# A change to a kernel

A Trainium2 kernel in raw Bass. Each change is traced through the code before it is run; then its result is given, and at the end why.

## The inputs

From the reference program:

~~~python
D_MODEL = 1024
BATCH = 1
SEQ = 256
DEPTH = 2
CHUNK = 64
N_A_LAYERS = DEPTH // 2
N_B_LAYERS = DEPTH - N_A_LAYERS
EPS = 1e-6
MA_HEADS = 8
MA_QK = 64
MA_V = D_MODEL // MA_HEADS
MA_CONV = 4
MA_QK_COLS = 2 * MA_HEADS * MA_QK
MA_PROJ = MA_QK_COLS + 2 * D_MODEL + 2 * MA_HEADS
SB_HEADS = 16
SB_DIM = D_MODEL // SB_HEADS
SB_BLOCK = 128
PEER_HEADS = 8
PEER_NKEYS = 128
PEER_EXPERTS = PEER_NKEYS * PEER_NKEYS
PEER_QDIM = 256
PEER_TOPK = 16
PEER_BLOCK = 128
PLE_DIM = 256
N_MIXERS = 2
D_FF = 2816
FFN_HALF = 0.5
MLA_HEADS = 16
MLA_Q_RANK = 512
MLA_KV_RANK = 256
MLA_NOPE = 64
MLA_ROPE = 32
MLA_V = 64
ROPE_THETA = 10000.0
FOX_HEADS = 16
FOX_HEAD_DIM = 64
Q_BLOCK = 128
N_MLA_LAYERS = (DEPTH + N_MIXERS - 1) // N_MIXERS
N_FOX_LAYERS = DEPTH // N_MIXERS
_drawn_inputs = setup_inputs
def setup_inputs(seed=0):
    out = dict(first_inputs(seed))
    for name, value in second_inputs(seed + 1).items():
        if name != "x":
            out[name + "_2"] = value
    return out
def setup_inputs(seed=0):
    import zlib
    import numpy as np
    out = dict(_drawn_inputs(seed))
    spreads = {}
    factors = {'ada_b': 3.315,
     'norm_mix_g': 6.409,
     'norm_ffn_g': 4.495,
     'ma_hnorm_g': 7.991,
     'kv_ada_b': 8.0,
     'kv_norm_g': 8.0,
     'k_norm_g': 8.0,
     'sb_q_norm_g': 8.0,
     'mla_g_q_lat_2': 3.612,
     'mla_g_qn_2': 3.76,
     'mla_g_kn_2': 3.477,
     'fox_g_qn_2': 3.949,
     'fox_g_kn_2': 3.056,
     'g_ple_2': 5.648}
    for name, (base, spread) in spreads.items():
        noise = np.random.default_rng([zlib.crc32(name.encode()), seed]).standard_normal(out[name].shape)
        drawn = base * np.exp(spread * noise) if base else spread * noise
        out[name] = __import__('jax').numpy.asarray(drawn.astype(out[name].dtype))
    for name, factor in factors.items():
        out[name] = (out[name] * factor).astype(out[name].dtype)
    return out
~~~

## The kernel

This version passes the check below. Parts that the changes do not touch are left out, as marked.

~~~python
import math
from contextlib import ExitStack
import numpy as np
import concourse.bass as bass
from concourse import mybir
F32 = mybir.dt.float32
F32R = mybir.dt.float32r
I32 = mybir.dt.int32
U32 = mybir.dt.uint32
ALU = mybir.AluOpType
ACT = mybir.ActivationFunctionType
AX = mybir.AxisListType
P = 128
S = 256
NT = S // P
D = 1024
KD = D // P
# ... lines 18 to 40 left out
def build(nc, d):
    ctx = ExitStack()
    with ctx:
# ... lines 44 to 53 left out
        MOD = sb("mod", [P, 6 * D])
# ... lines 55 to 64 left out
        groups_sum = sb("groups_sum", [P, P])
# ... lines 66 to 68 left out
        after = sb("after", [P, P])
# ... lines 70 to 96 left out
        PS = ctx.enter_context(nc.psum_tensor("ps", [P, 8, TW], F32))
# ... lines 98 to 108 left out
        PARTIAL = part(14464, 2, TW)
        CHUNKS = 28
        SUMS = 97
# ... lines 112 to 116 left out
        STAGES = []
        def stage(kind, **kw):
            kw["kind"] = kind
            kw["n"] = len(STAGES)
            STAGES.append(kw)
# ... lines 122 to 142 left out
        def model_prep(gain, soft=True, row=False):
            prep((lambda t: X[:, t, :], KD, gain, 0, 0), soft=soft, row=row)
        def model_norm(gain, shift=None, scale=None, ada=()):
            norm(lambda t: X[:, t, :], D, gain, shift, scale, ada=ada)
        def mod(i):
            return MOD[:, i * D:(i + 1) * D]
        def copy_to(dst, width=TW):
# ... lines 150 to 153 left out
        def ffn(name, gain, soft=True):
            model_prep(gain, soft=soft, row=True)
            stage("ffn", weights=name, soft=True)
        model_norm("norm_mix_g0", mod(0), mod(1), ada=(2, 3, 0, 1))
        m_qk, m_conv = part(0, 8, S), part(2048, 8, S)
# ... lines 159 to 161 left out
        stage("linearT", weights="ma_w_qk", tiles=2, dst=m_qk, soft=True)
        stage("mixer_in", soft=True, ada=(4, 5, 6, 7), sources=[("ma_w_g", n) for n in range(2)] +
              [("ma_w_vo", n) for n in range(16)])
        STAGES[-2]["ahead"] = STAGES[-1]
        STAGES[-1]["split_before"] = 2
        stage("mlstm", ada=(8, 9, 10, 11, 12, 13, 14, 15))
# ... lines 168 to 175 stand in the diff
        stage("weave", loads=loads * NT, gain=len(gains))
        gains.append(("norm_ffn_g1", D))
        def embed(i):
            model_prep(f"g_ple{i}")
            e_g, e_p = part(0, NT, D), part(2048, NT, 256)
            e_pT = part(2560, 2, S, of=AR), part(3072, 2, S, of=AR)
            linear(f"ple_gate{i}", KD, 2, TW, lambda t, j: ("sigmoid", e_g[:, t, j * TW:(j + 1) * TW]),
                   fetch=(f"p{i}", e_p, e_pT, i + 1), root=0, soft=True)
            linear(f"ple_proj{i}", 2, 2, TW,
                   lambda t, j: ("residual", X[:, t, j * TW:(j + 1) * TW], e_g[:, t, j * TW:(j + 1) * TW]),
                   soft=True, x=e_pT, of=STAGES[-1])
# ... lines 187 to 221 left out
        inputs_loaded = sem("inputs_loaded")
# ... lines 223 to 231 left out
        unit_used = sem("unit_used")
# ... lines 233 to 251 left out
        SEM = {n: sem(n) for n in names}
# ... lines 253 to 261 left out
        def own_counts(st):
# ... lines 263 to 278 left out
                n = (4 if isinstance(st["dst"], tuple) else 2) * st["tiles"]
                c = dict(bank_ready=3 * st["tiles"], turned_taken0=n, turned_taken1=n)
            elif k == "mixer_in":
                c = dict(gates_in=1, log_in=1, log_out=1, scan_ready=1, rowsT_ready=1, rows_taken=1, floor_ready=1,
                         conv_ready=8, bank_ready=4, bank_free0=4, bank_free1=4)
# ... lines 284 to 301 left out
            elif k == "queries":
                c = dict(bank_ready=12, turned_taken0=16, turned_taken1=8, query_low=8, sub_hi=1, sub_lo=1, scored=4,
                         score_out0=1, score_out1=1, score_out2=1, top_shifted=2, top_exp=2, picked=2)
# ... lines 305 to 318 left out
        for st in STAGES:
# ... lines 320 to 323 left out
            st["units"] = {"linear": st.get("tiles", 0) * st.get("kc", 0) // 2,
                           "linearT": st.get("tiles", 0) * KD // 2, "mixer_in": 18, "queries": 16,
                           "ffn": 3 * FB, "mla_in": 14, "fox_in": 25}.get(st["kind"], 0)
# ... lines 327 to 331 left out
        for st, after_ in zip(STAGES, STAGES[1:] + [{}]):
# ... lines 333 to 335 left out
        for n, st in enumerate(STAGES):
# ... lines 337 to 354 left out
            if st["kind"] == "attend":
                st["ahead"] = STAGES[n + 1]
                STAGES[n + 1]["split_before"] = EARLY
                STAGES[n + 1]["chunks"] = st
            st["pairs"] = [(4, 5), (6, 7), (2, 3)] if n and STAGES[n - 1]["kind"] == "prep" and not STAGES[n - 1]["bank0"] \
                else [(0, 1), (2, 3), (4, 5)]
        groups = [0]
        for st in STAGES[1:]:
            groups.append(groups[-1] + (not st.get("soft")))
        def at(st, name, n=0):
# ... lines 365 to 372 stand in the diff
        def loaded(r):
            return row_loaded[r % ROWS], 16 * (r // ROWS + 1)
        PACE = [0, 1, 2, 3, 4, 6, 7, 9, 10, 12, 13, 14, 15, 16, 17, 18, 20, 22, 24, 26, 28, 30, 31, 33, 34, 35, 36, 37,
                38, 40, 41, 43, 44, 45, 46, 47]
        def interleaved(gather, chain, last):
# ... lines 378 to 388 left out
                        while done < len(PACE) and PACE[done] <= w % 2 * TICKS + k:
                            next(running_chain)
                            done += 1
# ... lines 392 to 397 stand in the diff
        def leave(eng, st):
            if st["n"] + 1 == len(STAGES) or not STAGES[st["n"] + 1].get("soft"):
                eng.drain().then_inc(stage_done, 1)
# ... lines 401 to 481 left out
        m_cw = part(R0 + 8 * S + 64 + 12 * P, 8, 4)
# ... lines 483 to 516 left out
        def used(pos, turn=0):
            return RING + pos + 1 + turn * RING
        def split_hi(act, st, q, turn=0):
            if isinstance(q, int) and q < st.get("split_before", 0):
                return
            upper_part(act, st, q, turn)
# ... lines 523 to 527 left out
        def upper_part(act, st, q, turn=0):
# ... lines 529 to 532 left out
        def split_lo(dve, st, q, turn=0):
# ... lines 534 to 536 left out
        def lower_part(eng, e, st, q, turn=0):
# ... lines 538 to 543 left out
        def _(sp):
            def load(st, n, pos, turn):
                sp.wait_ge(unit_used, turn * RING + pos + 1)
                src = d[st["weights"]][n] if isinstance(n, int) else \
                    d[st["weights"]][bass.ds(n, 1)].rearrange("a p n -> (a p) n")
                sp.dma_start(W[:, pos % RING, 0:st["floats"]], src).then_inc(w_loaded[pos % RING], 16)
            def load_chunk(st, n, u):
                pos, c = chunk_at(st, n, u), st["ada"][n]
                if pos == RING:
                    sp.dma_start(X[:, :, :], d["x"]).then_inc(x_loaded, 16)
                if pos >= RING:
                    sp.wait_ge(unit_used, pos + 1)
                sp.dma_start(W[:, pos % RING, :], d["ada_w0"][4 * c + u] if c < 12 else d["ada_w1"][4 * (c - 12) + u]
                             ).then_inc(w_loaded[pos % RING], 16)
            for st in STAGES:
# ... lines 559 to 564 stand in the diff
                        for q in range(RING):
                            load(st, i * RING + q, pos + q, i)
                for q in range(turns * RING, units):
                    if st.get("sources"):
                        name, n = st["sources"][q]
                        pos = unit_at(st, q)
                        sp.wait_ge(unit_used, pos + 1)
                        sp.dma_start(W[:, pos % RING, 0:st["floats"]], d[name][n]
                                     ).then_inc(w_loaded[pos % RING], 16)
                        if st["kind"] == "mixer_in" and q < 16 and q % 2:
                            load_chunk(st, q // 4, q % 4 - 1)
                            load_chunk(st, q // 4, q % 4)
                    else:
                        load(st, q, pos + q, 0)
                for n, (name, idx, floats) in enumerate(st.get("loads", ())):
# ... lines 580 to 586 stand in the diff
            sp.dma_start(d["out"], X[:, :, :]).then_inc(stored, 16)
            sp.wait_ge(stored, 16)
        @block.gpsimd
        def _(pool):
# ... lines 591 to 596 left out
            pool.memset(groups_sum[:, :], 0.0)
# ... lines 598 to 660 left out
            def queries(st):
                def lower_query(n):
                    pool.wait_ge(SEM["turned_taken0"], at(st, "turned_taken0", n + 1))
# ... lines 664 to 700 left out
        def _(pe):
            mm, tr = nc.tensor.matmul, nc.tensor.transpose
            pe.wait_ge(consts_ready, 1)
            pe.drain().then_inc(unit_used, RING)
# ... lines 705 to 712 left out
            def moving(st, q, turn, lhs, kc, width, halves, free):
                per = kc // 2
                for u in range(per):
# ... lines 716 to 719 left out
                    for t in range(halves):
# ... lines 721 to 726 left out
                        if t == halves - 1:
                            ins.then_inc(unit_used, 1)
                        elif u == per - 1:
                            ins.then_inc(SEM["bank_ready"], 1)
            def chunks_ready(st, n):
                if st.get("chunks"):
                    pairs = st["chunks"]["kind"] == "attend"
                    pe.wait_ge(SEM["chunk_lo"], at(st["chunks"], "chunk_lo", n // 2 if pairs else n))
# ... lines 735 to 740 left out
            def prep(st):
# ... lines 742 to 747 left out
                for p in st["parts"]:
                    for c in range(p["chunks"]):
                        if st["woven"]:
                            pe.wait_ge(SEM["x_ready"], 3 * NT + c // (KD // 2))
                        elif st["soft"] and st["of_x"]:
                            pe.wait_ge(SEM["x_added"], at(st, "x_added") - (2 if c < KD // 2 else 0))
# ... lines 754 to 763 left out
            def linear(st):
# ... lines 765 to 776 left out
                            for t in range(NT):
                                ins = tr(PS[:, 0, k * S + t * P:k * S + (t + 1) * P], given[:, t, k * P:(k + 1) * P], ident[:, :])
                        ins.then_inc(SEM["side_turned"], 1)
                if st["of"]:
# ... lines 781 to 790 stand in the diff
                pos = chunk_at(st, n, u)
                pe.wait_ge(w_loaded[pos % RING], (pos // RING + 1) * 16)
                w = W[:, pos % RING, :].rearrange("p (k n) -> p k n", n=TW)
                for k in range(2):
                    kk = 2 * u + k
                    g = kk % 4
                    ins = mm(PS[32 * g:32 * g + 32, bank, :], ccol[:, kk:kk + 1].to_broadcast([P, 32]), w[:, k, :],
# ... lines 798 to 809 stand in the diff
                    if st["n"] == 0 and n == 0:
                        pe.wait_ge(SEM["cond_ready"], 1)
                    products(st, n)
                    if st["n"] == 0 and n == 1:
                        pe.wait_ge(bias_loaded, 16 * 6)
                    if n:
                        whole(st, n - 1)
                if st["ada"]:
                    whole(st, len(st["ada"]) - 1)
            def linearT(st):
                input_turned(st)
                for j in range(st["tiles"]):
                    for u in range(KD // 2):
                        w = [x.rearrange("p (k n) -> p k n", n=TW) for x in unit_of(st, j * KD // 2 + u)]
                        for b in range(4):
# ... lines 825 to 835 left out
                            if b == 3:
                                ins.then_inc(unit_used, 1)
                            elif u == KD // 2 - 1:
                                ins.then_inc(SEM["bank_ready"], 1)
            def mixer_in(st):
                before = STAGES[st["n"] - 1]
                def between_units(q):
                    if q and q % 4 == 0:
                        whole(st, q // 4 - 1)
                    if q < 16 and q % 2:
# ... lines 846 to 848 left out
                        elif q % 4 == 1:
                            pe.wait_ge(SEM["parts_ready"], at(st, "parts_ready", q // 4))
                        product(st, q // 4, q % 4 - 1, 6)
                        product(st, q // 4, q % 4, 6)
                for n in range(2):
                    pe.wait_ge(SEM[f"turned_taken{n}"], at(before, f"turned_taken{n}", 1))
                for g in range(2):
# ... lines 856 to 860 left out
                    ins.then_inc(unit_used, 1)
                    between_units(g)
                for j in range(4):
# ... lines 864 to 873 left out
                    for u in range(4):
                        q = 2 + 4 * j + u
                        w = [x.rearrange("p (k n) -> p k n", n=TW) for x in unit_of(st, q)]
                        for t in range(NT):
# ... lines 878 to 883 left out
                            if t == 1:
                                ins.then_inc(unit_used, 1)
# ... lines 886 to 902 left out
            def block_of(st, u0, kc, xt, pair, free=None, chunks=None):
                for u in range(kc // 2):
# ... lines 905 to 907 left out
                    for t in range(NT):
# ... lines 909 to 914 left out
                        if t == 1:
                            ins.then_inc(unit_used, 1)
                        elif u == kc // 2 - 1:
                            ins.then_inc(SEM["bank_ready"], 1)
            def half_heads(st, u0, part_, pair, chunks=None):
                for i in range(2):
# ... lines 921 to 924 left out
                    for t in range(NT):
# ... lines 926 to 930 left out
                        if t == 1:
                            ins.then_inc(unit_used, 1)
# ... lines 933 to 961 left out
            def fox_in(st):
# ... lines 963 to 971 left out
                ins.then_inc(unit_used, 1)
# ... lines 973 to 1027 left out
            def queries(st):
                def bank_clear(n):
# ... lines 1030 to 1033 left out
                    elif n >= 14:
                        pe.wait_ge(SEM["turned_taken0"], at(st, "turned_taken0", n - 5))
# ... lines 1036 to 1043 left out
                for q in range(16):
                    j, u = divmod(q, 4)
                    w = [x.rearrange("p (k n) -> p k n", n=TW) for x in unit_of(st, q)]
                    for b in range(4):
# ... lines 1048 to 1050 left out
                        for k in range(2):
                            for m, (a, c) in enumerate(PASSES):
                                ins = mm(PS[:, QUERY_BANK[n], 0:S], w[c][:, k, b * P:(b + 1) * P], XT[a][:, 2 * u + k, :],
                                         start=u + k + m == 0, stop=u == 3 and k == 1 and m == 2)
                        if b == 3:
                            ins.then_inc(unit_used, 1)
                        elif u == 3:
                            ins.then_inc(SEM["bank_ready"], 1)
                    if q == 8:
# ... lines 1060 to 1075 stand in the diff
                    if w == 0 and k == 4:
                        pe.wait_ge(gains_loaded, 16 * (len(column_gains) + 10))
                        for n, x in enumerate((mod(1), KVMOD[:, D:2 * D], mod(0), KVMOD[:, 0:D])):
                            for k_ in range(KD):
                                tr(PS[:, 3, 128 + KD * n + k_:129 + KD * n + k_], x[0:1, k_ * P:(k_ + 1) * P], ident[0:1, 0:1])
# ... lines 1081 to 1103 left out
                def chain(t):
                    turns, cols, units = 14 * t, 12 * t, st["unit0"] + len(st["loads"]) // NT * t
# ... lines 1106 to 1115 left out
                    def column(x=w_xT):
# ... lines 1117 to 1120 left out
                        for u in range(4):
                            pe.wait_ge(w_loaded[units % RING], (units // RING + 1) * 16)
# ... lines 1123 to 1125 left out
                            ins.then_inc(unit_used, 1)
# ... lines 1127 to 1218 left out
                    pe.wait_ge(w_loaded[units % RING], (units // RING + 1) * 16)
                    for b in range(16):
                        ins = mm(PS[:, 3 + b // 4, b % 4 * P:(b % 4 + 1) * P], w_queryT[:, b, :],
                                 W[:, units % RING, b % 2 * PK:(b % 2 + 1) * PK], start=True, stop=True)
                        if b % 4 == 3:
                            ins.then_inc(unit_used if b == 15 else SEM["key_scores"], 1)
# ... lines 1225 to 1228 left out
            def scores(st, g):
                if g >= 2:
                    pe.wait_ge(SEM["scores_taken"], at(st, "scores_taken", g - 1))
# ... lines 1232 to 1238 left out
            def attend(st):
# ... lines 1240 to 1251 left out
                def values(g):
# ... lines 1253 to 1255 left out
                    if g == 0:
                        pe.wait_ge(SEM["scores_taken"], at(st, "scores_taken", 3))
# ... lines 1258 to 1285 left out
                pe.wait_ge(SEM["scores_taken"], at(st, "scores_taken", 4))
# ... lines 1287 to 1295 left out
            def ffn(st):
                def gate_up(q, f, turn, lap):
                    for a in range(2):
                        w = [x.rearrange("p (k n) -> p k n", n=P) for x in unit_of(st, q + a, turn)]
                        bank = 2 * (f % 2) + a
# ... lines 1301 to 1331 left out
                for half in range(2):
# ... lines 1333 to 1336 left out
                    ins.then_inc(unit_used if half else SEM["first_half"], 1)
# ... lines 1338 to 1346 left out
        def _(act):
# ... lines 1348 to 1361 left out
            act.dma_start(bias8[0:MH, :], d["ma_b_if"]).then_inc(inputs_loaded, 16)
            act.dma_start(bias16[:, :], d["fox_b_f"]).then_inc(inputs_loaded, 16)
            act.dma_start(m_cw, d["conv_w"]).then_inc(inputs_loaded, 16)
# ... lines 1365 to 1371 left out
            def ahead(st):
# ... lines 1373 to 1395 left out
            def roots_spread(st, bank):
                if st["row_of"]:
                    act.wait_ge(SEM["rs_spread"], at(st["row_of"], "rs_spread", 1))
                    f(rs_row[:, :], PS[:, bank, 0:S], ACT.Copy).then_inc(SEM["row_ready"], 1)
            def linear(st):
# ... lines 1401 to 1405 left out
                for j in range(st["tiles"]):
# ... lines 1407 to 1414 left out
                    for t in range(NT):
                        what, dst, *_ = st["out"](t, j)
                        if what in ("sigmoid", "copy by ACT") or (what == "copy" and t == 0):
                            if t == 0:
                                act.wait_ge(SEM["bank_ready"], at(st, "bank_ready", j + 1))
                            else:
                                act.wait_ge(unit_used, used(st["unit0"] + (j + 1) * per - 1))
# ... lines 1422 to 1434 left out
            def linearT(st):
# ... lines 1436 to 1438 left out
                for j in range(st["tiles"]):
# ... lines 1440 to 1443 left out
                    for b in range(0, 4, 1 if parts_ else 2):
                        n = 4 * j + b
                        if b == 3:
                            act.wait_ge(unit_used, used(st["unit0"] + 4 * j + 3))
                        else:
                            act.wait_ge(SEM["bank_ready"], at(st, "bank_ready", 3 * j + b + 1))
                        f((st["dst"][0] if parts_ else st["dst"])[:, n, :], PS[:, n % 8, 0:S], ACT.Copy
                          ).then_inc(SEM["turned_taken0"], 1)
            def log_sigmoid_in(m, pre, a, e):
# ... lines 1453 to 1456 left out
                f(e[0:m, :], e[0:m, :], ACT.Ln, bias=1.0).then_inc(SEM["log_out"], 1)
            def mixer_in(st):
                def tile_taken(j):
                    for t in range(NT):
                        if t == 0:
                            act.wait_ge(SEM["bank_ready"], at(st, "bank_ready", j + 1))
                        else:
                            act.wait_ge(unit_used, used(unit_at(st, 5 + 4 * j)))
# ... lines 1465 to 1470 left out
                for q in range(1, 18):
# ... lines 1472 to 1475 left out
                    if q == 1:
                        act.wait_ge(inputs_loaded, 16 * 3)
                        act.wait_ge(unit_used, used(unit_at(st, 1)))
# ... lines 1479 to 1486 left out
                    if q in (6, 8, 10, 12):
                        for b in range(q - 6, q - 4):
                            act.wait_ge(SEM["conv_ready"], at(st, "conv_ready", b + 1))
# ... lines 1490 to 1495 left out
            def taken(st, jobs):
                n = 0
                for _, chunks, width, dst in jobs:
                    for t in range(NT):
                        for c0 in range(0, chunks, 4):
                            if n % 2 == 0 or isinstance(dst, tuple):
                                c1 = min(c0 + 4, chunks)
                                act.wait_ge(SEM["turned"], at(st, "turned", n + 1))
                                f((dst[0] if isinstance(dst, tuple) else dst)[0:width, c0:c1, t * P:(t + 1) * P],
                                  PS[0:width, n % 8, 0:(c1 - c0) * P].rearrange("p (a b) -> p a b", b=P),
                                  ACT.Copy).then_inc(SEM["turned_taken0"], 1)
# ... lines 1507 to 1529 left out
            def headnorm(st):
# ... lines 1531 to 1537 left out
                f(rms[:, 0:m], ss[:, 0:m], ACT.Sqrt, scale=1.0 / st["hd"], bias=eps[:, 0:1]).then_inc(SEM["rms_ready"], 1)
                modulations(st)
            def mlstm(st):
# ... lines 1541 to 1543 left out
                for h in range(MH):
                    act.wait_ge(SEM["exponent_ready"], at(st, "exponent_ready", h + 1))
                    f(m_w[:, h % 2, :], m_w[:, h % 2, :], ACT.Exp).then_inc(SEM["exp_ready"], 1)
                    part_of(st, h)
                    if 0 < h:
                        modulated(st, h - 1)
                modulated(st, MH - 1)
# ... lines 1551 to 1557 stand in the diff
                    if n >= 8:
                        f(QUERY_RAW[:, n, :], src, ACT.Copy)
                    f(QUERY[0][:, n, :], src, ACT.Copy).then_inc(SEM["turned_taken0"], 1)
                def scores_taken(half, bank, b):
                    act.wait_ge(SEM["scored"], at(st, "scored", 2 * half + bank % 2 + 1))
                    return f(SCORE[:, b:b + 4, :], PS[:, bank, :].rearrange("p (a b) -> p a b", b=P), ACT.Copy)
# ... lines 1564 to 1567 left out
                for q in range(8):
                    split_hi(act, st, q)
                act.wait_ge(keys_loaded, 16)
                f(KEYS[0], KEYS_RAW, ACT.Copy).then_inc(SEM["sub_hi"], 1)
                for n in range(4):
                    query_taken(n)
                split_hi(act, st, 8)
# ... lines 1575 to 1588 stand in the diff
                scores_taken(1, 4, 8)
# ... lines 1590 to 1609 stand in the diff
                for n in range(first, end):
                    part_of(st, n)
                    if n > first:
                        modulated(st, n - 1)
                if end > first:
                    modulated(st, end - 1)
            def weave(st):
# ... lines 1617 to 1664 left out
                def chain(t):
                    turns, cols, units = 14 * t, 12 * t, st["unit0"] + len(st["loads"]) // NT * t
# ... lines 1667 to 1672 left out
                    def taken(dst, jobs=2, gain=1.0):
                        nonlocal turns
                        for b in range(jobs):
                            act.wait_ge(SEM["tile_turned"], turns + 1)
                            f(dst[:, 4 * b:4 * b + 4, :], PS[:, 3 + turns % 2, :].rearrange("p (a b) -> p a b", b=P),
                              ACT.Copy, scale=gain).then_inc(SEM["tile_taken"], 1)
# ... lines 1679 to 1685 left out
                    def column(dst):
                        nonlocal cols, units
                        units += 4
                        act.wait_ge(unit_used, used(units - 1))
                        if dst is not None:
                            f(dst, PS[:, 5 + cols % 3, :], ACT.Copy).then_inc(SEM["col_taken"], 1)
                        cols += 1
                    def soft(g):
# ... lines 1694 to 1699 left out
                        f(x, x, ACT.Ln, bias=1.0).then_inc(SEM["soft_ready"], 1)
# ... lines 1701 to 1735 left out
                    for g in range(4):
# ... lines 1737 to 1743 left out
                        f(H[:, t, g * 256:(g + 1) * 256], PS[:, 7, 0:256], ACT.Copy).then_inc(SEM["values_taken"], 1)
# ... lines 1745 to 1764 left out
                    for b in range(4):
                        if b == 3:
                            act.wait_ge(unit_used, used(units))
# ... lines 1768 to 1777 left out
            def block_taken(st, n, t, dst, root):
# ... lines 1779 to 1783 left out
                f(dst, src, ACT.Copy, scale=tok_rs[:, 2 * root + t:2 * root + t + 1]).then_inc(SEM[f"bank_free{t}"], 1)
            def heads_taken(st, first, dst, width, gain):
                for n in range(first, first + 8, 2):
                    act.wait_ge(SEM["turned"], at(st, "turned", n + 1))
                    t, h0 = n % 8 // 4, n % 4 * 4
                    f(dst[0:width, h0:h0 + 4, t * P:(t + 1) * P],
                      PS[0:width, n % 4, :].rearrange("p (a b) -> p a b", b=P), ACT.Copy,
                      scale=gain_cols[0:width, gain:gain + 1]).then_inc(SEM["turned_taken0"], 1)
# ... lines 1792 to 1796 left out
            def mla_in(st):
# ... lines 1798 to 1817 left out
                for t in range(NT):
                    ins = f(rms[:, t * AH:(t + 1) * AH], ss[:, t * AH:(t + 1) * AH], ACT.Sqrt, scale=1.0 / MLA_D,
                            bias=pe_bias[:, t:t + 1])
# ... lines 1821 to 1834 left out
                f(rms[:, 32:64], ss[:, 32:64], ACT.Sqrt, bias=eps_of[:, 0:1]).then_inc(SEM["rms_ready"], 1)
# ... lines 1836 to 1839 left out
            def fox_in(st):
# ... lines 1841 to 1854 left out
                f(rms[:, 0:32], ss[:, 0:32], ACT.Sqrt, scale=1.0 / FOX_D, bias=eps[:, 0:1]).then_inc(SEM["rms_ready"], 1)
# ... lines 1856 to 1866 left out
                f(f_q[:, :, :, FOX_D:FOX_D + 1], ss[:, 32:64].rearrange("p (t h o) -> p t h o", t=NT, o=1), ACT.Sqrt,
                  bias=eps_of[:, 1:2]).then_inc(SEM["rms_ready"], 1)
# ... lines 1869 to 1916 left out
            def ffn(st):
                def hidden(fb, i):
# ... lines 1919 to 1921 left out
                    if fb == FB - 1:
                        act.wait_ge(unit_used, used(st["unit0"] + 3 * fb - 1))
                        f(f_low[:, b, 0, :], PS[:, 2 * b, S:2 * S], ACT.Copy).then_inc(SEM["hidden_low"], 1)
                    else:
                        act.wait_ge(unit_used, used(st["unit0"] + (1 if fb == 0 else 3 * fb), i))
                        f(f_low[:, b], PS[:, 2 * b:2 * b + 2, S:2 * S], ACT.Copy).then_inc(SEM["hidden_low"], 1)
                    act.wait_ge(SEM["hidden_gate"], at(st, "hidden_gate", fb + 1) + 2 * i)
                    f(f_gate[:, b, :], f_gate[:, b, :], ACT.Silu).then_inc(SEM["hidden_silu"], 1)
                    if fb == FB - 1:
                        act.wait_ge(unit_used, used(st["unit0"] + 3 * fb))
                        f(f_low[:, b, 1, :], PS[:, 2 * b + 1, S:2 * S], ACT.Copy).then_inc(SEM["hidden_low"], 1)
                    act.wait_ge(SEM["hidden_raw"], at(st, "hidden_raw", fb + 1) + 2 * i)
                    f(f_hidden[0][:, b, :], f_raw[:, b, :], ACT.Copy).then_inc(SEM["hidden_hi"], 1)
# ... lines 1935 to 1949 left out
        def _(dve):
            v = nc.vector
            tt, ts, stt, cp = v.tensor_tensor, v.tensor_scalar, v.scalar_tensor_tensor, v.tensor_copy
            dve.wait_ge(consts_ready, 1)
            def rope_angles():
# ... lines 1955 to 1981 left out
                ts(r_ang, r_ang, 3.1415925, -3.1415925, ALU.min, ALU.max).then_inc(SEM["angles_ready"], 1)
            def ahead(st):
# ... lines 1984 to 2009 left out
            def linear(st):
# ... lines 2011 to 2014 left out
                for j in range(st["tiles"]):
# ... lines 2016 to 2019 left out
                    for t in range(NT):
                        what, dst, *gate = st["out"](t, j)
                        if what == "residual" or (what == "copy" and t == 1):
                            if t == 0:
                                dve.wait_ge(SEM["bank_ready"], at(st, "bank_ready", j + 1))
                            else:
                                dve.wait_ge(unit_used, used(st["unit0"] + (j + 1) * per - 1))
                            src = PS[:, st["pairs"][j % PAIRS][t], 0:st["width"]]
                            if what == "copy":
# ... lines 2029 to 2032 left out
                                else:
                                    ins = ts(dst, src, tok_rs[:, 2 * st["root"] + t:2 * st["root"] + t + 1], None, ALU.mult)
                                ins.then_inc(SEM[f"bank_free{t}"], 1)
                            elif gate[0] is None:
                                tt(dst, dst, src, ALU.add).then_inc(SEM["x_added"], 1)
                            else:
# ... lines 2039 to 2042 left out
                                tt(dst, dst, tmp, ALU.add).then_inc(SEM["x_added"], 1)
                if st["fetch"]:
                    hi, lo = st["fetch"][2]
# ... lines 2046 to 2051 stand in the diff
                for q in range(4):
                    split_lo(dve, st, q)
                for j in range(st["tiles"]):
                    for q in range(4 * j + 4, min(4 * j + 8, st["units"])):
# ... lines 2056 to 2061 stand in the diff
                            dve.wait_ge(SEM["turned_taken0"], at(st, "turned_taken0", n + 1))
                            tt(st["dst"][1][:, n, :], PS[:, n % 8, 0:S], st["dst"][0][:, n, :].bitcast(F32),
                               ALU.subtract).then_inc(SEM["turned_taken1"], 1)
                            continue
                        if b == 3:
                            dve.wait_ge(unit_used, used(st["unit0"] + 4 * j + 3))
# ... lines 2068 to 2070 left out
            def log_sigmoid_cumsum(st, m, pre, e, t_, out):
                dve.wait_ge(SEM["gates_in"], at(st, "gates_in", 1))
                dve.wait_ge(SEM["log_out"], at(st, "log_out", 1))
                stt(t_[0:m, :], pre[0:m, :], 0.0, e[0:m, :], ALU.min, ALU.subtract)
                dve.drain()
                v.tensor_tensor_scan(out=out[0:m, :], data0=t_[0:m, :], data1=zrow[0:m, 0:S].bitcast(F32), initial=0.0,
# ... lines 2077 to 2089 stand in the diff
                    dve.drain()
                    v.tensor_tensor_scan(out=g_m[0:MH, :], data0=g_r[0:MH, :], data1=g_r[0:MH, :], initial=0.0,
                                         op0=ALU.max, op1=ALU.max)
                    dve.drain()
# ... lines 2094 to 2100 stand in the diff
                    if q == 2:
# ... lines 2102 to 2109 stand in the diff
            def taken(st, jobs):
                n = 0
                for _, chunks, width, dst in jobs:
                    for t in range(NT):
                        for c0 in range(0, chunks, 4):
                            c1 = min(c0 + 4, chunks)
                            if isinstance(dst, tuple):
                                dve.wait_ge(SEM["turned_taken0"], at(st, "turned_taken0", n + 1))
# ... lines 2118 to 2129 left out
            def norm(st):
# ... lines 2131 to 2133 left out
                if not st["n"]:
                    dve.wait_ge(SEM["whole_taken"], at(st, "whole_taken", 2))
# ... lines 2136 to 2149 left out
                for c in range(0 if st["n"] else 2):
                    dve.wait_ge(SEM["whole_taken"], at(st, "whole_taken", 3 + c))
# ... lines 2152 to 2183 left out
            def mlstm(st):
                def exponent(h):
# ... lines 2186 to 2193 left out
                    ts(m_w[:, b, :], m_w[:, b, :], 0.0, None, ALU.min).then_inc(SEM["exponent_ready"], 1)
# ... lines 2195 to 2289 left out
            def queries(st):
                def lower_query(n):
                    dve.wait_ge(SEM["turned_taken0"], at(st, "turned_taken0", n + 1))
# ... lines 2293 to 2303 left out
                dve.wait_ge(SEM["score_out0"], at(st, "score_out0", 1))
# ... lines 2305 to 2760 left out
~~~

## The check

Each version is built for the chip and then run in the instruction-level simulator with its race detector on. The run must end, and the outputs must be finite and agree with the reference within bounds. A version can fail by a data race, a semaphore race, a deadlock, NaN or inf, wrong values, a read of memory that it has not written, or a refusal by the build. The simulator fills memory that was never written with NaN and refuses most reads of bytes that still belong to an earlier tile.

## Change 1, to the kernel above

~~~diff
--- before.py
+++ after.py
@@ -168,8 +168,8 @@
         headnorm(MH, MV, (m_h, "ma_hnorm_g", 1.0), times=m_o, ada=(26, 27))
         turn([(lambda t, k: m_h[:, t, k * P:(k + 1) * P], KD, P, XT)])
         linear("ma_w_out", KD, 2, TW, residual(mod(2)), soft=True)
-        model_norm("norm_ffn_g0", mod(3), mod(4), ada=(16, 17))
-        stage("queries", weights="peer_w_q0", ada=(18, 19, 20, 21, 24, 25, 22, 23), soft=True)
+        model_norm("norm_ffn_g0", mod(3), mod(4), ada=(16,))
+        stage("queries", weights="peer_w_q0", ada=(17, 18, 19, 20, 21, 24, 25, 22, 23), soft=True)
         loads = [("kv_w", n, UNIT) for n in range(16)] + [("sb_w_q", n, UNIT) for n in range(8)] + \
                 [("sb_w_out", n, UNIT) for n in range(8)] + [("peer_w_q1", n, UNIT) for n in range(16)] + \
                 [("sub_keys1", 0, 2 * PK)]
@@ -365,8 +365,12 @@
             return base[st["n"]][name] + n
         def unit_at(st, q):
             woven = st["kind"] == "mixer_in"
+            if st["kind"] == "queries":
+                return st["unit0"] + q + 4 * (q > 9) + 4 * (q > 12)
             return st["unit0"] + (q + min(q, 16) // 2 * 2 if woven else q)
         def chunk_at(st, n, u):
+            if st["kind"] == "queries" and n < 2:
+                return st["unit0"] + (10, 17)[n] + u
             return st["unit0"] + 8 * n + 4 * (u // 2) + 2 + u % 2 if st["kind"] == "mixer_in" else st["ada0"] + 4 * n + u
         def window(w):
             return w // 4, w // 2 % 2, w % 2
@@ -392,6 +396,12 @@
             last(1)
         def spare_banks(st):
             return {"mlstm": [(6, 7)], "mixer_in": [(6, 7)], "queries": [(0, 1), (2, 3)]}.get(st["kind"], [(4, 5), (6, 7)])
+        def chunk_banks(st, n):
+            pairs = [(6, 7)] if st["kind"] == "queries" and n < 2 else spare_banks(st)
+            return pairs[n % len(pairs)]
+        def last_in_banks(st, n):
+            same = [m for m in range(n) if chunk_banks(st, m) == chunk_banks(st, n)]
+            return same[-1] if same else None
         def enter(eng, st):
             if st["n"] and not st.get("soft"):
                 eng.wait_ge(stage_done, 4 * groups[st["n"]])
@@ -559,6 +569,13 @@
                 units, pos = st["units"], st["unit0"]
                 if st["kind"] == "queries":
                     sp.dma_start(A[:, 15488:15488 + 2 * PK], d["sub_keys0"][0]).then_inc(keys_loaded, 16)
+                if st["kind"] == "queries":
+                    for q in range(units):
+                        load(st, q, unit_at(st, q), 0)
+                        if q in (9, 12):
+                            for u in range(KD // 2):
+                                load_chunk(st, q // 12, u)
+                    units = 0
                 turns = units // RING if units >= 2 * RING and not st.get("sources") else 0
                 if turns:
                     with sp.Fori(0, turns) as i:
@@ -580,7 +597,7 @@
                     sp.wait_ge(unit_used, pos + n + 1)
                     sp.dma_start(W[:, (pos + n) % RING, 0:floats], d[name][idx]
                                  ).then_inc(w_loaded[(pos + n) % RING], 16)
-                for n in range(0 if st["kind"] == "mixer_in" else len(st.get("ada", ()))):
+                for n in range({"mixer_in": 4, "queries": 2}.get(st["kind"], 0), len(st.get("ada", ()))):
                     for u in range(KD // 2):
                         load_chunk(st, n, u)
             sp.wait_ge(stage_done, 4 * (groups[-1] + 1))
@@ -781,10 +798,9 @@
                     for t in range(NT):
                         pe.wait_ge(SEM[f"bank_free{t}"], at(st, f"bank_free{t}"))
             def products(st, n):
-                pairs = spare_banks(st)
-                bank = pairs[n % len(pairs)][0]
-                if n >= len(pairs):
-                    pe.wait_ge(SEM["parts_ready"], at(st, "parts_ready", n - len(pairs) + 1))
+                bank, before = chunk_banks(st, n)[0], last_in_banks(st, n)
+                if before is not None:
+                    pe.wait_ge(SEM["parts_ready"], at(st, "parts_ready", before + 1))
                 for u in range(KD // 2):
                     product(st, n, u, bank)
             def product(st, n, u, bank):
@@ -798,12 +814,12 @@
                              start=kk < 4, stop=kk >= 4)
                 ins.then_inc(unit_used, 1)
             def whole(st, n):
-                pairs = spare_banks(st)
-                if n >= len(pairs):
-                    pe.wait_ge(SEM["whole_taken"], at(st, "whole_taken", n - len(pairs) + 1))
+                before = last_in_banks(st, n)
+                if before is not None:
+                    pe.wait_ge(SEM["whole_taken"], at(st, "whole_taken", before + 1))
                 pe.wait_ge(SEM["parts_ready"], at(st, "parts_ready", n + 1))
                 k, c = SUMS + CHUNKS, st["ada"][n]
-                mm(PS[:, pairs[n % len(pairs)][1], :], groups_sum[0:k, c:c + 1].to_broadcast([k, P]), PARTIAL[0:k, n % 2, :],
+                mm(PS[:, chunk_banks(st, n)[1], :], groups_sum[0:k, c:c + 1].to_broadcast([k, P]), PARTIAL[0:k, n % 2, :],
                    start=True, stop=True).then_inc(SEM["whole_ready"], 1)
             def modulations(st):
                 for n in range(len(st["ada"])):
@@ -1060,16 +1076,21 @@
                         pe.wait_ge(SEM["turned_taken1"], at(st, "turned_taken1", 8))
                         pe.wait_ge(SEM["sub_lo"], at(st, "sub_lo", 1))
                         key_products(0, 0, 0)
+                    if q in (9, 12):
+                        products(st, q // 12)
+                    if q in (10, 13):
+                        whole(st, q // 13)
                 pe.wait_ge(SEM["query_low"], at(st, "query_low", 8))
                 key_products(0, 8, 4)
-                products(st, 0)
+                products(st, 2)
                 pe.wait_ge(SEM["score_out2"], at(st, "score_out2", 1))
+                pe.wait_ge(SEM["whole_taken"], at(st, "whole_taken", 2))
                 key_products(1, 0, 4)
                 key_products(1, 8, 6)
-                for n in range(1, 8):
+                for n in range(3, 9):
                     products(st, n)
                     whole(st, n - 1)
-                whole(st, 7)
+                whole(st, 8)
             def weave(st):
                 def gather(w, k):
                     layer, t, kind = window(w)
@@ -1551,7 +1572,7 @@
             def queries(st):
                 def query_taken(n):
                     if n % 4 == 3:
-                        act.wait_ge(unit_used, used(st["unit0"] + n))
+                        act.wait_ge(unit_used, used(unit_at(st, n)))
                     else:
                         act.wait_ge(SEM["bank_ready"], at(st, "bank_ready", n // 4 * 3 + n % 4 + 1))
                     src = PS[:, QUERY_BANK[n], 0:S]
@@ -1575,14 +1596,19 @@
                 split_hi(act, st, 9)
                 for n in range(4, 8):
                     query_taken(n)
+                scores_taken(0, 0, 0).then_inc(SEM["score_out0"], 1)
                 split_hi(act, st, 10)
-                scores_taken(0, 0, 0).then_inc(SEM["score_out0"], 1)
-                for q in range(11, 14):
-                    split_hi(act, st, q)
+                part_of(st, 0)
+                split_hi(act, st, 11)
+                modulated(st, 0)
+                split_hi(act, st, 12)
                 for n in range(8, 12):
                     query_taken(n)
-                for q in range(14, 16):
-                    split_hi(act, st, q)
+                split_hi(act, st, 13)
+                part_of(st, 1)
+                split_hi(act, st, 14)
+                modulated(st, 1)
+                split_hi(act, st, 15)
                 for n in range(12, 16):
                     query_taken(n)
                 top_exp(0)
@@ -1590,20 +1616,18 @@
                 scores_taken(1, 5, 12).then_inc(SEM["score_out2"], 1)
                 f(GATE0, mod(5), ACT.Copy)
                 act.drain()
-                modulations(st, 0, 6)
+                modulations(st, 2, 7)
                 top_exp(1)
-                modulations(st, 6)
+                modulations(st, 7)
             def part_of(st, n):
                 act.wait_ge(unit_used, used(chunk_at(st, n, 3)))
                 if n >= 2:
                     act.wait_ge(SEM["whole_ready"], at(st, "whole_ready", n - 1))
-                pairs = spare_banks(st)
-                f(PARTIAL[0:SUMS, n % 2, :], PS[0:SUMS, pairs[n % len(pairs)][0], :], ACT.Copy).then_inc(SEM["parts_ready"], 1)
+                f(PARTIAL[0:SUMS, n % 2, :], PS[0:SUMS, chunk_banks(st, n)[0], :], ACT.Copy).then_inc(SEM["parts_ready"], 1)
             def modulated(st, n):
-                pairs = spare_banks(st)
                 dst, is_scale = modulation(st["ada"][n])
                 act.wait_ge(SEM["whole_ready"], at(st, "whole_ready", n + 1))
-                f(dst, PS[:, pairs[n % len(pairs)][1], :], ACT.Copy, bias=1.0 if is_scale else 0.0
+                f(dst, PS[:, chunk_banks(st, n)[1], :], ACT.Copy, bias=1.0 if is_scale else 0.0
                   ).then_inc(SEM["whole_taken"], 1)
             def modulations(st, first=0, end=None):
                 end = len(st["ada"]) if end is None else end
@@ -2046,6 +2070,13 @@
                     dve.wait_ge(SEM["side_hi"], at(st, "side_hi", 1))
                     tt(lo, PS[:, 0, :].rearrange("p (a b) -> p a b", b=S), hi.bitcast(F32), ALU.subtract
                        ).then_inc(SEM["side_lo"], 1)
+            def conv(st, b):
+                ts(m_conv[:, b, :], m_qk[:, b, :], m_cw[:, b, 3:4], None, ALU.mult)
+                for back in (1, 2, 3):
+                    dve.drain()
+                    ins = stt(m_conv[:, b, back:S], m_qk[:, b, 0:S - back], m_cw[:, b, 3 - back:4 - back],
+                              m_conv[:, b, back:S], ALU.mult, ALU.add)
+                ins.then_inc(SEM["conv_ready"], 1)
             def linearT(st):
                 parts_ = isinstance(st["dst"], tuple)
                 pool_split(st)
@@ -2056,6 +2087,10 @@
                         split_lo(dve, st, q)
                     if j == st["tiles"] - 1:
                         ahead(st)
+                        dve.wait_ge(inputs_loaded, 16 * 3)
+                        dve.wait_ge(SEM["turned_taken0"], at(st, "turned_taken0", 2))
+                        for b in range(4):
+                            conv(st["ahead"], b)
                     for b in range(4) if parts_ else (1, 3):
                         n = 4 * j + b
                         if parts_:
@@ -2077,13 +2112,6 @@
                                      op0=ALU.add, op1=ALU.add)
                 dve.drain().then_inc(SEM["log_in"], 1)
             def mixer_in(st):
-                def conv(b):
-                    ts(m_conv[:, b, :], m_qk[:, b, :], m_cw[:, b, 3:4], None, ALU.mult)
-                    for back in (1, 2, 3):
-                        dve.drain()
-                        ins = stt(m_conv[:, b, back:S], m_qk[:, b, 0:S - back], m_cw[:, b, 3 - back:4 - back],
-                                  m_conv[:, b, back:S], ALU.mult, ALU.add)
-                    ins.then_inc(SEM["conv_ready"], 1)
                 def scans():
                     log_sigmoid_cumsum(st, MH, g_f, g_e, g_t, g_b)
                     tt(g_r[0:MH, :], g_i[0:MH, :], g_b[0:MH, :], ALU.subtract)
@@ -2094,7 +2122,6 @@
                     stt(g_floor[0:MH, :], g_b[0:MH, :], -1.0, g_m[0:MH, :], ALU.mult, ALU.subtract)
                     dve.drain().then_inc(SEM["scan_ready"], 1)
                 split_lo(dve, st, 2)
-                dve.wait_ge(inputs_loaded, 16 * 3)
                 dve.wait_ge(SEM["turned_taken0"], at(st, "turned_taken0"))
                 for q in range(1, 16):
                     split_lo(dve, st, q + 2)
@@ -2102,8 +2129,8 @@
                         scans()
                     if q == 8:
                         rope_angles()
-                    if q in (3, 4, 5, 6, 7, 9, 10, 11):
-                        conv(q - 3 - (q > 8))
+                    if q in (4, 6, 7, 9):
+                        conv(st, {4: 4, 6: 5, 7: 6, 9: 7}[q])
                     if q == 14:
                         dve.wait_ge(SEM["rowsT_ready"], at(st, "rowsT_ready", 1))
                         cp(m_rT, PS[:, 4, 0:NT * MH].rearrange("p (a b) -> p a b", b=MH)).then_inc(SEM["rows_taken"], 1)
~~~

### Trace

1. The hunks, in diff order.
   - Stage list: column block 17 moves from the norm to the front of the queries list (1 and 9 entries).
   - `unit_at` and `chunk_at`: new ring positions for queries.
   - `chunk_banks`, `last_in_banks`: PSUM pairs, with (6,7) for queries n<2.
   - SP: queries units and chunks 0 and 1 interleaved; the tail loop starts at 4 or 2.
   - PE `products`, `whole`: bank and wait through the helpers.
   - PE queries: products after q=9 and 12, whole after q=10 and 13, a `whole_taken` wait, loop 3..8.
   - ACT queries: order, `used(unit_at(st, n))`, modulations split 2..6 and 7..8.
   - DVE: `conv` lifted out, blocks 0..3 in linearT, 4..7 in mixer_in.

2. Ring positions. `unit_at` gives q 0..9 → 0..9, q 10..12 → 14..16, q 13..15 → 21..23. `chunk_at` gives chunk 0 → 10..13 and chunk 1 → 17..20. Together they cover 0..23 once. Chunk 2 is at `ada0 + 8`. With 16 own units and no loads that is unit0+24, if `ada0` follows the own units as the old formula implies; its assignment is not printed. The last of 9 chunks ends at unit0+51, and 16+36 = 52 units.

3. SP order: q=9, then `load_chunk(st, 0, u)`, q=10..12, then chunk 1, q=13..15. `units = 0` makes `turns` 0 and the generic loop empty. The tail starts at n=2; mixer_in starts at 4 and has exactly four ada entries, so it still adds none. SP order equals position order. Each wait is `unit_used >= pos+1`, which the initial RING increment offsets.

4. PE order must bump `unit_used` in the same order, because waits read it as a position. q=9 ends position 9, `products(st, 0)` gives 10..13, q=10 gives 14, q=12 gives 16, `products(st, 1)` gives 17..20, q=13 gives 21. It matches. ACT for n=11 waits `used(unit_at(11))`, position 15, where old `unit0 + 11` would now be a chunk. For n=15 it waits on position 23. The splitters' position lines are left out, but the same `unit_of` and `split_*` already serve mixer_in with non-linear positions.

5. Can PE and ACT lock in queries? PE ends q=9 and q=10, then `whole(0)` waits `parts_ready` 1. ACT issues split 10, then `part_of(0)`, which needs only position 13. `part_of(0)` does not wait for `whole`. ACT then splits 11 and runs `modulated(0)`. PE needs split 11 only after `whole(0)`. At q=12 PE needs `turned_taken0` 9 for n=14; ACT does query 8 after split 12, and query 11 needs position 15 only. `products(1)` has before=0 and waits `parts_ready` 1, already given. After q=13, `whole(1)` waits `whole_taken` 1 and `parts_ready` 2. ACT reaches `part_of(1)` after split 13 without needing q=14. No cycle.

6. The tail. PE runs `products(2)` in bank 0 with no earlier chunk there, the place and bank of the old `products(0)`. Then it runs key products, `products(3)` in bank 2, and `whole(2)` in bank 1. For n=4, before=2 gives `parts_ready` 3. ACT `part_of(4)` waits `whole_ready` 3, met by `whole(2)`, which PE issues before `products(4)`. At the ACT break, modulated 6 needs `whole_ready` 7. PE runs `products(7)` behind `parts_ready` 6, then `whole(6)` behind `parts_ready` 7 and `whole_taken` 5. Last, `whole(8)` waits `parts_ready` 9 and `whole_taken` 7; ACT issues part 8 before modulated 7. The counts close.

7. PARTIAL slots: part 2 overwrites slot 0 after `whole_ready` 1, and part 3 overwrites slot 1 after 2. Part 0 follows the norm's only whole, whose ACT `modulated` already waited on it. `whole` and `part_of` agree on n % 2.

8. Banks 6 and 7. Chunk 0 enters bank 6 after q=9. Queries 0..7 are out by then, since PE waited `turned_taken1` 8 in the `q == 8` branch. Later, `key_products(1, 8, 6)` is guarded by the new `whole_taken` 2, and the ACT read of bank 6 precedes it. Does any of queries 8..15 use bank 6 or 7? A full-width chunk there would destroy its sum. `QUERY_BANK` is left out. Printed facts: n=14 waits on query 8, key scores occupy banks 0 and 1 after q=8, and bank_clear has further unprinted branches. Either 2..5 then 0,1, or 2..7, fits those facts. No printed line places a query in 6 or 7, so this cannot be called a fault, but it remains the main exposure.

9. Modulation destinations. Block 18 is now written during queries at `modulated(1)`. If it is part of the mod(3) that the norm reads, that write follows `whole_ready` 2, which follows PE products on XT and therefore the DVE norm. Block 17, if mod(2), had its layer-0 reader in the preceding linear. Blocks 22 and 23 stay last, after the `GATE0` copy of mod(5). The order of destinations is sound.

10. Conv in linearT, j=1. Blocks 0 and 2 are written by ACT, and `turned_taken0` at count 2 covers both. Blocks 1 and 3 are DVE's own copies from j=0. Issue order alone does not make a same-engine read safe, by the Trainium skill's VectorE page. However, conv of block 0 runs three `dve.drain()` calls before block 1 is read, so both copies have finished. `m_cw` is the third ACT load, covered by `inputs_loaded` 48. `m_conv` at 2048..4095 is disjoint from `m_qk` at 0..2047. Other tenants of that range in stage 0 are not printed, but PE has already consumed XT by then.

11. Conv now runs ahead of the DVE evictions of n=5 and 7. Can mixer_in overwrite banks 5 or 7 early? The first weight unit whose lower part DVE makes in mixer_in itself is q=2. DVE's `split_lo(dve, st, 2)` follows those evictions in its stream, and `whole(0)` comes only at q=4. Gate units need just the first `turned_taken` counts and DVE's `ahead`, which still precedes conv. Bank 6 is evicted by ACT, which conv does not delay.

12. mixer_in blocks 4..7 are convolved at q=4, 6, 7, 9, behind `turned_taken0` at full count. The last odd block, 7, is read at q=9 after many drains. Block 5 at q=6 likewise follows block 4's drains. ACT at q=6, 8, 10, 12 wants counts 2, 4, 6, 8. The first four exist before the stage, 5 and 6 come at DVE q=4 and 6, and 7 and 8 at q=7 and 9. Before, the eighth came at q=11, so every wait is met earlier. Total `conv_ready` stays 8, and linearT waits on none of them.

13. Weighing. Positions, counts, PARTIAL slots and conv dependencies all close. The riskiest new access is the chunk product in bank 6 in the middle of the queries; `turned_taken1` 8 before it and `whole_taken` 2 after it close the printed neighbours. The unprinted bank table leaves a residual chance of wrong values. The forecast is that the version passes.

Verdict before the run: it passes the check (chance of passing: 73 in 100).

### Result

The version passed the check. It also gave the right result on a Trainium2 chip.

## Why change 1 passed

A near version failed with a data race:

~~~text
PsumBankConflict: PSUM bank conflict (core 0): Activation READ(ps) and the earlier PE WRITE(ps) both use PSUM bank 5, partitions 0-31, and nothing orders them: the earlier instruction is PE instruction #1120 and engine Activation is only synchronized with PE instructions through #1114.
Prior Instruction I-7566 :  PE Matmult out=[dt.float32@ps_set+2560:[[4096, 128], [1, 256]]] in=[dt.float32r@sb_xT_set+3840:[[4096, 128], [1, 256]], dt.float32r@sb_w_hi_set+6016:[[6144, 128], [1, 128]]] start_tensor_calc=False stop_tensor_calc=True tile_size=(128, 128) tile_position=(0, 0)  update:S[unit_used]++1
[cut]
~~~

From that version to this one:

~~~diff
--- before.py
+++ after.py
@@ -1573,5 +1573,5 @@
                 def query_taken(n):
                     if n % 4 == 3:
-                        act.wait_ge(unit_used, used(st["unit0"] + n))
+                        act.wait_ge(unit_used, used(unit_at(st, n)))
                     else:
                         act.wait_ge(SEM["bank_ready"], at(st, "bank_ready", n // 4 * 3 + n % 4 + 1))
~~~

In this change a query's number stops being its ring position: `unit_at` puts q=11 at 15 and q=15 at 23, while chunk 0 takes 10..13 and chunk 1 takes 17..20. `unit_used` counts positions in PE order, so every wait on it has to be translated. For n=11 and n=15 the eviction's last matmul signals only `unit_used`, and `act.wait_ge(unit_used, used(unit_at(st, n)))` waits for exactly that increment.

The near version kept `used(st["unit0"] + n)`. For n=11 that is position 11, a chunk 0 product that PE issues before q=10. ACT's newest PE ordering is then `bank_ready` from n=10. One query's group per unit is 2 values of k times 3 passes, six matmuls, and the message has PE #1120 with ACT synchronised through #1114, six apart. The blamed matmul is the last of its group and updates `unit_used`. It is likely n=11, the first such case in ACT order; n=15 would show the same gap, and the message names neither.

The rule comes from the message and from the Trainium skill's PSUM page: two engines on one bank and quadrant need an order between them. With unshifted positions the old expression was right, since unit n held query n's last unit.

The trace in hindsight. Step 4 decided it: it puts n=11 on position 15 and n=15 on position 23, and says the old `unit0 + 11` would be a chunk. Step 10 is false in "PE has already consumed XT by then": the printed waits DVE has passed at that point, `turned_taken0` count 2 and `unit_used` for n=3, show only that tile 0's products are done; tile 1's products, units 4..7, may still be running. Step 2 rested on the unprinted `ada0`, step 8 on the unprinted `QUERY_BANK`, and step 11 partly on mixer_in's left-out waits. The pass settles step 8's doubt for this kernel: chunks in banks 6 and 7 spoiled no query sum. The message adds that one of the queries uses bank 5.

To carry over. When other work is inserted into a stage whose semaphore counts ring positions, recompute every wait built from the old start plus index, on each engine, and check which increment it now meets.
